# A change to a kernel

A Trainium2 kernel in raw Bass. Each change is traced through the code before it is run; then its result is given, and at the end why.

## The inputs

From the reference program:

~~~python
D_MODEL = 1024
BATCH = 1
SEQ = 256
DEPTH = 2
N_MEM = 256
HEAD_DIM = 64
SWA_HEADS = 8
SWA_KV_HEADS = 2
SWA_GROUP = SWA_HEADS // SWA_KV_HEADS
WINDOW = 128
SB_HEADS = 8
SB_BLOCK = 128
HGRN_HEAD_DIM = 128
HGRN_HEADS = D_MODEL // HGRN_HEAD_DIM
HGRN_CHUNK = 32
XA_HEADS = 4
XA_HEAD_DIM = D_MODEL // XA_HEADS
D_FF = 128 * ((8 * D_MODEL // 3 + 127) // 128)
CONV_WIDTH = 3
ROPE_THETA = 10000.0
EPS = 1e-6
N_EVEN = (DEPTH + 1) // 2
N_ODD = DEPTH // 2
SWA_Q_W = SWA_HEADS * HEAD_DIM
SWA_KV_W = SWA_KV_HEADS * HEAD_DIM
SB_W = SB_HEADS * HEAD_DIM
AB_IN = SWA_Q_W + 2 * SWA_KV_W + 3 * SB_W
AB_OUT = SWA_Q_W + SB_W
N_MIXERS = 2
POOL_WINDOWS = (2, 4, 8, 16)
POOL_GROUPS = len(POOL_WINDOWS)
POOL_GROUP_DIM = D_MODEL // POOL_GROUPS
N_HEADS = 16
N_KV_GROUPS = 4
HEADS_PER_GROUP = N_HEADS // N_KV_GROUPS
HEAD_DIM_2 = D_MODEL // N_HEADS
Q_DIM = N_HEADS * HEAD_DIM_2
KV_DIM = N_KV_GROUPS * HEAD_DIM_2
N_BRANCHES = 3
CMP_STRIDE = 16
CMP_BLOCK = 2 * CMP_STRIDE
def setup_inputs(seed=0):
    out = dict(first_inputs(seed))
    for name, value in second_inputs(seed + 1).items():
        if name != "x":
            out[name + "_2"] = value
    return out
def setup_inputs(seed=0):
    import zlib
    import numpy as np
    out = dict(_drawn_inputs(seed))
    spreads = {}
    factors = {'norm_cross': 8.0,
     'norm_mem': 5.31,
     'swa_q_norm': 5.954,
     'swa_k_norm': 7.579,
     'hgrn_o_norm': 3.441,
     'xa_q_norm': 8.0,
     'xa_k_norm': 7.681,
     'nsa_pe_k_2': 23.017,
     'nsa_pe_v_2': 3.737,
     'swa_sinks': 8.0}
    for name, (base, spread) in spreads.items():
        noise = np.random.default_rng([zlib.crc32(name.encode()), seed]).standard_normal(out[name].shape)
        drawn = base * np.exp(spread * noise) if base else spread * noise
        out[name] = __import__('jax').numpy.asarray(drawn.astype(out[name].dtype))
    for name, factor in factors.items():
        out[name] = (out[name] * factor).astype(out[name].dtype)
    return out
~~~

## The kernel

This version passes the check below. Parts that the changes do not touch are left out, as marked.

~~~python
from contextlib import ExitStack
import concourse.bass as bass
import numpy as np
from concourse import mybir
F32 = mybir.dt.float32
F32R = mybir.dt.float32r
I32 = mybir.dt.int32
U32 = mybir.dt.uint32
ALU = mybir.AluOpType
ACT = mybir.ActivationFunctionType
AX = mybir.AxisListType.X
P = 128
T = 256
D = 1024
NB = D // P
BLK = T
SLOT = 16 * P
QUARTERS = 4
BANKS = 3
RAWS = 6
DEPTH = 4
# ... lines 22 to 24 left out
HALF = MOE_FF // 2
ALPHA = 4.0 ** 0.25
NCMP = 15
MASKED = -1.0e30
HG_LEVELS = 7
# ... lines 30 to 41 left out
    for layer in range(2):
# ... lines 43 to 61 left out
PHASES, PER_EXPERT, SLOTS = plan()
ARENA = 53184
FIRST = SLOTS - 8 * PER_EXPERT
AHEAD = 3
STREAM = SLOTS + DEPTH
CONST = {}
# ... lines 68 to 84 left out
def build(nc, stream, x_in, mem_in, pos_in, params, consts, stage_consts, w1_in, out):
    ctx = ExitStack()
    with ctx:
# ... lines 88 to 90 left out
        def sb(name, cols, dt=F32):
            at = used[0]
# ... lines 93 to 96 left out
        def over(name, first, cols, dt=F32, skip=0):
            return nc.alloc_sbuf_tensor_at(name, [P, cols], dt, offset=placed[first] + skip * 4)
        def sem(name):
            return ctx.enter_context(nc.semaphore(name))
        raw = [sb(f"raw{i}", SLOT) for i in range(RAWS)]
# ... lines 102 to 106 left out
        ahi = sb("ahi", HALF * BLK, F32R)
        alo = sb("alo", HALF * BLK, F32R)
        hf = sb("hf", NB * BLK)
# ... lines 110 to 112 left out
        stage = sb("stage", 1024)
        zero = sb("zero", P, F32R)
        small = sb("small", 640)
        idx = sb("idx", 16, U32)
        few = sb("few", 1, I32)
# ... lines 118 to 123 stand in the diff
        def C(name, a=0, n=None):
            at, size = CONST[name]
            return const[:, at + a:at + (size if n is None else a + n)]
        def R(name, a=0, n=1):
            return par[:, PARAM[name][0] + a:PARAM[name][0] + a + n]
        def W(block, n=1):
            return work[:, block * BLK:(block + n) * BLK]
        def Wc(col, n):
# ... lines 132 to 134 left out
        def banks(b, n=2):
            return ps[:, b:b + n, :].rearrange("p b c -> p (b c)")
        def r3(ap, b):
            return ap.rearrange("p (b c) -> p b c", b=b)
        raw_loaded = [sem(f"raw_loaded{i}") for i in range(RAWS)]
        hi_ready = sem("hi_ready")
        lo_ready = [sem(f"lo_ready{i}") for i in range(RAWS)]
        slot_used = sem("slot_used")
        banks_drained = sem("banks_drained")
# ... lines 144 to 147 left out
        dve_step = sem("dve_step")
        act_step = sem("act_step")
# ... lines 150 to 153 left out
        stage_loaded = sem("stage_loaded")
# ... lines 155 to 165 left out
        h_ready = sem("h_ready")
# ... lines 167 to 179 left out
        v_turned = sem("v_turned")
        v_copied = sem("v_copied")
# ... lines 182 to 194 left out
        cs_ready = sem("cs_ready")
        d_ready = sem("d_ready")
        a_ready = sem("a_ready")
# ... lines 198 to 203 stand in the diff
        hg_d = sem("hg_d")
        hg_e = sem("hg_e")
        hg_x = sem("hg_x")
        hg_s = sem("hg_s")
        hg_a = sem("hg_a")
        hg_o = sem("hg_o")
        hg_osq = sem("hg_osq")
        hg_gate = sem("hg_gate")
        hg_osum = sem("hg_osum")
        hg_orstd = sem("hg_orstd")
# ... lines 214 to 260 left out
        FEW_TAKE = 24 * BLK
# ... lines 262 to 268 left out
        PROBS = [Wc(10752, 1024), Wc(11776, 1024), hf[:, 0:1024]]
        MEAN_BANK = (4, 0, 3, 0)
        STATS = (0, 32, 576)
        PT = [probs_t[:, 1024 * i:1024 * (i + 1)] for i in range(2)]
        ROPED = (0, 2, 4, 6, 12, 16)
        ROPE_BANK = (3, 4, 5, 6, 0, 1)
# ... lines 275 to 281 stand in the diff
        def key_tiles(kind, qt):
            return 1 if kind != "xa" and qt == 0 else 2
        def units(kind):
# ... lines 285 to 288 left out
            return [(0, qt, 0) for qt in range(2)]
        def hi_at(g, odd=0):
            return (g + odd * PER_EXPERT) % DEPTH
# ... lines 292 to 297 stand in the diff
                    body(pair * 2 + odd, odd)
        def wait_lo(eng, g, e=0):
            eng.wait_ge(lo_ready[g % RAWS], e * (PER_EXPERT // RAWS) + (g // RAWS + 1))
# ... lines 301 to 304 left out
        def _(sp):
            sp.dma_start(x[:, :], x_in).then_inc(x_loaded, 16)
            sp.dma_start(const[:, :], consts).then_inc(params_loaded, 16)
            sp.dma_start(par[:, :], params).then_inc(params_loaded, 16)
# ... lines 309 to 323 stand in the diff
            sp.wait_ge(out_stored, 16 * QUARTERS)
        @block.gpsimd
        def _(pool):
            def split_lo(g, e=0, odd=0):
                pool.wait_ge(hi_ready, e * PER_EXPERT + (g + 1))
                nc.gpsimd.tensor_tensor(wlo[g % RAWS][:, :], raw[g % RAWS][:, :], whi[hi_at(g, odd)][:, :].bitcast(F32),
                                        ALU.subtract).then_inc(lo_ready[g % RAWS], 1)
# ... lines 331 to 342 left out
        def _(act):
            chain = [0]
            def link(ins):
                chain[0] += 1
                ins.then_inc(act_step, 1)
                act.wait_ge(act_step, chain[0])
            def split_hi(g, e=0, odd=0):
                act.wait_ge(raw_loaded[g % RAWS], e * (16 * PER_EXPERT // RAWS) + 16 * (g // RAWS + 1))
                if g >= DEPTH:
                    act.wait_ge(slot_used, e * PER_EXPERT + (g - DEPTH + 1))
                nc.scalar.activation(whi[hi_at(g, odd)][:, :], raw[g % RAWS][:, :], ACT.Copy).then_inc(hi_ready, 1)
            def split_phase(name, then=None):
                ph = PHASES[name]
                for s in range(ph.n):
                    split_hi(ph.g + s + DEPTH)
                    if then is not None and s in then:
                        then[s]()
# ... lines 360 to 420 left out
            act.dma_start(stage[:, :], stage_consts[STAGE["attn"]]).then_inc(stage_loaded, 16)
# ... lines 422 to 424 left out
            def swa_rstd():
                act.wait_ge(head_sums, 1)
                link(nc.scalar.activation(W(23, 5), banks(3, 3)[:, 0:5 * BLK], ACT.Ln, scale=1.0 / 64, bias=C("eps6")))
                nc.scalar.activation(W(23, 5), W(23, 5), ACT.Exp, scale=-0.5).then_inc(head_rstd, 1)
            split_phase("ab_in", {3: swa_rstd})
            softmax_act("swa", SWA_U)
            for st in range(5):
                if st < 4:
# ... lines 433 to 436 left out
                    nc.scalar.activation(SB_T[u % 2], SB_T[u % 2], ACT.Ln, bias=1.0).then_inc(soft_ready, 1)
                if st >= 1:
                    u = st - 1
                    act.wait_ge(d_ready, u + 1)
                    at_least(act, sb_pv_done, u - 1)
                    nc.scalar.activation(PT[u % 2], PROBS[u % 3], ACT.Exp).then_inc(a_ready, 1)
            xa_act(0, "ab_out")
            norm_act(3, D, 1e-6)
            ffn_act(0, True)
            act.dma_start(stage[:, :], stage_consts[STAGE["hgrn"]]).then_inc(stage_loaded, 16)
# ... lines 447 to 471 stand in the diff
            ffn_act(1, True)
            split_phase("pool")
            norm_act(8, D, 1e-5)
            act.dma_start(stage[:, :], stage_consts[STAGE["nsa"]]).then_inc(stage_loaded, 16)
# ... lines 476 to 488 left out
            nc.scalar.activation(Wc(10240, 480), Wc(10240, 480), ACT.Exp).then_inc(cmp_exp, 1)
# ... lines 490 to 493 left out
            nc.scalar.activation(small[:, 504:506], small[:, 504:506], ACT.Exp).then_inc(top2_exp, 1)
            act.wait_ge(x_turned, 1)
            nc.scalar.activation(FEW_TOK, banks(3, 4), ACT.Copy).then_inc(x_tokens, 1)
            def few_keep_hi(e, j):
                act.wait_ge(few_turned, e * (2 * HALF) + (j + 1))
                nc.scalar.activation(few_act(ahi, j % HALF), ps[:, 7, 0:P], ACT.Copy).then_inc(few_act_hi, 1)
# ... lines 500 to 539 left out
        def _(pe):
# ... lines 541 to 559 left out
            def proj_pe(name, h, then=None):
                ph = PHASES[name]
                for s in range(ph.n):
                    proj_slot(ph, s, h=h)
                    if then is not None and s in then:
                        then[s]()
# ... lines 566 to 607 left out
            def turn(dst, src):
                return nc.tensor.transpose(dst, src, C("ident"))
            def softmax_pe(kind, u0, o0, q_at, k_at, v_at, cmp=None):
                us = units(kind)
                branches = 2 if kind == "nsa" else 1
                for step in range(len(us) + 3):
                    if step < len(us):
# ... lines 615 to 618 left out
                        for h in range(4):
                            for last_c, (q, kk) in zip((False, True) if kind == "xa" else (True,), zip(q_at(g, h, qt), k_at(g, h, br))):
                                at = place(kind, h)
# ... lines 622 to 634 left out
                    if step >= 3:
# ... lines 636 to 644 left out
                        for h in range(4):
                            at = 2 * place(kind, h)
# ... lines 647 to 653 left out
                            half = 64 * (h % 2)
# ... lines 655 to 665 left out
            def xa_pe(layer, h):
                proj_pe(f"kv{layer}", h, {1: lambda: norm_pe(layer * 4 + 2)})
                def turn_values():
                    pe.wait_ge(banks_drained, PHASES[f"kv{layer}"].e + PHASES[f"kv{layer}"].n)
                    for tt in range(2):
                        for b in range(8):
                            n = tt * 8 + b
                            last = turn(ps[:, 4 + n // 4, (n % 4) * P:(n % 4 + 1) * P], W(8 + b)[:, tt * P:(tt + 1) * P])
                    last.then_inc(v_turned, 1)
                def head_sums_of(squares_at, src, heads, bank):
                    pe.wait_ge(xa_squares, 5 * layer + squares_at)
                    for n in heads:
                        for b in range(2):
                            last = mm(ps[:, bank + n // 2, (n % 2) * 256:(n % 2 + 1) * 256], C("ones"),
# ... lines 680 to 686 stand in the diff
                                             3: lambda: head_sums_of(5, hf, (2, 3), 6)})
                pe.wait_ge(heads_ready, 2 + layer)
                softmax_pe("xa", XA_U[layer], XA_O[layer],
# ... lines 690 to 692 left out
                proj_pe(f"o{layer}", h + 2)
# ... lines 694 to 712 left out
            pe.wait_ge(banks_drained, PHASES["ab_in"].e + PHASES["ab_in"].n)
# ... lines 714 to 725 left out
            for st in range(6):
# ... lines 727 to 746 left out
                if st >= 2:
# ... lines 748 to 750 left out
                    at_least(pe, o_drained, o - 1)
# ... lines 752 to 755 left out
                    last.then_inc(sb_pv_done, 1)
            proj_pe("ab_out", 2, {1: lambda: norm_pe(1)})
            xa_pe(0, 3)
# ... lines 759 to 791 stand in the diff
                o = lambda t: ps[:, h // 2, (h % 2) * 256 + t * P:(h % 2) * 256 + (t + 1) * P]
# ... lines 793 to 804 stand in the diff
            ffn_pe(1, 12)
            ph = PHASES["pool"]
            wait_lo(pe, ph.g)
            hi, lo = whi[hi_at(ph.g)], wlo[ph.g % RAWS]
            pe.wait_ge(banks_drained, ph.e)
            for g in range(4):
                pe.wait_ge(h_ready, QUARTERS * 12 + g + 1)
# ... lines 812 to 817 left out
                last.then_inc(pool_ps if g < 3 else slot_used, 1)
            layer_norm_pe(0, lambda c: pe.wait_ge(pool_added, c + 1) if c < 3 else pe.wait_ge(banks_drained, ph.e + 1))
            ffn_pe(2, 14)
            layer_norm_pe(1, lambda c: pe.wait_ge(acc_drained, QUARTERS * 2 + c + 1))
            e_nsa = PHASES["nsa_in"].e
            def group_copies():
                pe.wait_ge(banks_drained, e_nsa + 6)
# ... lines 825 to 861 left out
            mm(ps[:, 3, 0:60], C("rot"), small[:, 288:348], start=True, stop=True).then_inc(cmp_rot, 1)
            pe.wait_ge(cmp_roped, 1)
            for qt in range(2):
                for h in range(16):
                    g, rows = h // 4, slice(64 * (h % 2), 64 * (h % 2) + 64)
                    at = (qt * 8 + h // 2) * NCMP
# ... lines 868 to 871 left out
            for n, b0 in enumerate((12, 16)):
                for g in range(4):
                    last = mm(ps[:, 2 * n + g // 2, (g % 2) * 256:(g % 2 + 1) * 256], C(f"dup{g % 2}"), W(b0 + g // 2),
                              start=True, stop=True)
            last.then_inc(dup_ready, 1)
            for n, b0 in enumerate((14, 18)):
                for tt in range(2):
                    for b in range(2):
                        last = turn(ps[:, 6 + n, (tt * 2 + b) * P:(tt * 2 + b + 1) * P], W(b0 + b)[:, tt * P:(tt + 1) * P])
# ... lines 881 to 887 stand in the diff
                    last = turn(ps[0:NCMP, 2 * n + h // 4, (h % 4) * P:(h % 4 + 1) * P],
                                Wc(10240 + ((head % 2) * 16 + (n % 2) * 8 + head // 2) * NCMP, NCMP))
            last.then_inc(cmp_turned, 1)
# ... lines 891 to 898 left out
            layer_norm_pe(2, lambda c: pe.wait_ge(banks_drained, PHASES["nsa_out"].e + c + 1))
            for b in range(NB):
                if b % 2 == 0:
                    pe.wait_ge(x_ready, QUARTERS * 2 + b // 2 + 1)
                mm(ps[0:8, 0, 0:BLK], R("router", b * 8, 8), xb(b), start=(b == 0), stop=(b == NB - 1)).then_inc(logits_t, 1)
# ... lines 904 to 929 left out
            def few_gu(gu, s, e, j):
# ... lines 931 to 934 left out
                for c in range(NB):
                    at = slice(c * P, (c + 1) * P)
# ... lines 937 to 1019 left out
        def _(dve):
            chain, order = [0], [dve_step]
            V = nc.vector
            def step(ins):
                chain[0] = chain[0] + 1
                ins.then_inc(order[0], 1)
            def sync():
                dve.wait_ge(order[0], chain[0])
            def link(ins):
                step(ins)
                sync()
            def split_lo(g, e=0, odd=0):
                dve.wait_ge(hi_ready, e * PER_EXPERT + (g + 1))
                V.tensor_tensor(wlo[g % RAWS][:, :], raw[g % RAWS][:, :], whi[hi_at(g, odd)][:, :].bitcast(F32),
                                ALU.subtract).then_inc(lo_ready[g % RAWS], 1)
            def drain(ph, s, write):
                dve.wait_ge(slot_used, ph.g + s + 1)
                write((ph.g + s) % BANKS, s).then_inc(banks_drained, 1)
            def proj_copy(name, b0, then=None):
                ph = PHASES[name]
                for s in range(ph.n):
                    drain(ph, s, lambda bank, s: V.tensor_copy(Wc(s * 512 + b0 * BLK, 512), ps[:, bank, :]))
                    if then is not None and s in then:
                        then[s]()
                    split_lo(ph.g + s + AHEAD)
                dve.wait_ge(banks_drained, ph.e + ph.n)
# ... lines 1046 to 1066 left out
            def staged(*stages):
                done = {}
                for t in range(QUARTERS + len(stages) - 1):
                    for j, stage_of in enumerate(stages):
                        c = t - j
                        if 0 <= c < QUARTERS:
                            if j:
                                dve.wait_ge(order[0], done[j - 1, c])
                            stage_of(c)
                            done[j, c] = chain[0]
            def to_hi(src):
                return lambda c: step(V.tensor_copy(q4(hh, c), q4(src, c)))
            def to_lo(src):
                return lambda c: V.tensor_tensor(q4(hl, c), q4(src, c), q4(hh, c).bitcast(F32), ALU.subtract).then_inc(h_ready, 1)
            def split_h(src):
                staged(to_hi(src), to_lo(src))
# ... lines 1083 to 1095 left out
            def layer_norm(i, g_at, last=False):
# ... lines 1097 to 1103 left out
                def scale(c):
# ... lines 1105 to 1119 left out
            def softmax_dve(kind, u0, o0, scale, mask, o_blocks):
                us = units(kind)
                branches = 2 if kind == "nsa" else 1
                for st in range(len(us) + 3):
# ... lines 1124 to 1141 left out
                    if 1 <= st <= len(us):
# ... lines 1143 to 1149 left out
                        if kind == "nsa":
                            at = 64 + qt * 48 + g * 12
# ... lines 1152 to 1220 left out
            def split_act(s, f):
                at = slice(s * BLK, (s + 1) * BLK)
                link(V.tensor_copy(ahi[:, at], f))
                V.tensor_tensor(alo[:, at], f, ahi[:, at].bitcast(F32), ALU.subtract).then_inc(act_ready, 1)
            def xa(layer, before):
# ... lines 1226 to 1232 left out
                dve.wait_ge(h_ready, QUARTERS * (3 + 6 * layer))
# ... lines 1234 to 1239 left out
                def query_squares(s):
                    if s == 0:
                        dve.wait_ge(h_ready, QUARTERS * (4 + 6 * layer))
                    dve.wait_ge(banks_drained, e0 + s + 1)
                    V.tensor_tensor(q4(hf, s), W(16 + 2 * s, 2), W(16 + 2 * s, 2), ALU.mult).then_inc(xa_squares, 1)
                def scale_heads(heads, blk, gain, r, after):
                    dve.wait_ge(xa_rstd, 3 * layer + after)
                    for h in heads:
                        for c in range(2):
                            ins = V.scalar_tensor_tensor(out=W(blk + 2 * h + c), in0=W(blk + 2 * h + c), scalar=R(gain, 2 * layer + c),
# ... lines 1250 to 1256 stand in the diff
                    if s == 0:
                        keep_values()
                    if s == 2:
                        scale_heads(range(4), 0, "xa_k", 46, 1)
                proj_copy(f"q{layer}", 16, {s: lambda s=s: after_slot(s) for s in range(4)})
# ... lines 1262 to 1267 left out
            def attention_whole(outputs):
                dve.wait_ge(o_drained, outputs)
                V.memset(small[:, 639:640], 0.0).then_inc(h_ready, QUARTERS)
# ... lines 1271 to 1318 left out
            for st in range(6):
                if st < 4:
# ... lines 1321 to 1323 left out
                    V.tensor_tensor(r3(PROBS[u % 3], 2), r3(banks(0), 2), stage[:, 512:1024].unsqueeze(1).to_broadcast([P, 2, 512]),
                                    ALU.add).then_inc(z_masked, 1)
                if 1 <= st < 5:
# ... lines 1327 to 1329 left out
                    V.scalar_tensor_tensor(out=t, in0=z, scalar=0.0, in1=t, op0=ALU.max, op1=ALU.add).then_inc(sp_ready, 1)
                    dve.wait_ge(cs_ready, u + 1)
                    V.tensor_tensor(z, z, banks(2), ALU.subtract).then_inc(d_ready, 1)
# ... lines 1333 to 1342 left out
            link(V.tensor_tensor(small[:, 408:416], R("lb", 0, 8), R("lb", 8, 8), ALU.max))
            step(V.tensor_tensor(small[:, 400:408], R("lb", 0, 8), small[:, 408:416], ALU.subtract))
            V.tensor_tensor(small[:, 408:416], R("lb", 8, 8), small[:, 408:416], ALU.subtract).then_inc(hg_lb, 1)
            dve.wait_ge(hg_lb_exp, 1)
# ... lines 1347 to 1428 stand in the diff
            pad = 16
            sums = [Wc(4352 * i, NB * (pad + BLK)).rearrange("p (b t) -> p b t", b=NB) for i in range(2)]
            for i in range(2):
                step(V.memset(sums[i][:, :, 0:pad], 0.0))
            dve.wait_ge(stage_loaded, 48)
            xp = x[:, :].rearrange("p (b t) -> p b t", b=NB)
# ... lines 1435 to 1448 left out
            for g in range(4):
                if g < 3:
                    dve.wait_ge(pool_ps, g + 1)
                else:
                    dve.wait_ge(slot_used, PHASES["pool"].g + 1)
# ... lines 1454 to 1496 left out
            rope(small[:, 288:348], ps[:, 3, 0:60], 4, C("cend_cos"), C("cend_sin"), small[:, 348:408]).then_inc(cmp_roped, 1)
# ... lines 1498 to 1509 left out
            V.tensor_tensor(rows_of(pc), rows_of(pc), wide(small[:, 512:544]), ALU.subtract).then_inc(cmp_shifted, 1)
# ... lines 1511 to 1514 left out
            for n in range(4):
                odd, qt = n // 2, n % 2
                rows = small[:, 544 + 8 * n:552 + 8 * n]
                step(V.scalar_tensor_tensor(out=rows, in0=rows, scalar=C("cmp_any", qt, 1),
                                            in1=small[:, 64 + qt * 48 + odd * 3:64 + qt * 48 + odd * 3 + 43:6],
                                            op0=ALU.mult, op1=ALU.mult))
            sync()
# ... lines 1522 to 1528 stand in the diff
                ins = V.tensor_copy(r3(Wc(PCT[n // 2], 2048)[0:NCMP, :], 8)[:, :, (n % 2) * P:(n % 2 + 1) * P],
                                    banks(2 * n)[0:NCMP, :].rearrange("p (h t) -> p h t", h=8))
                if n < 3:
                    step(ins)
            ins.then_inc(cmp_ready, 1)
            softmax_dve("nsa", NSA_U, NSA_O, 64 ** -0.5, lambda qt: stage[:, qt * 256:(qt + 1) * 256], lambda g: (2 * g, 2))
# ... lines 1535 to 1538 left out
            dve.wait_ge(logits_t, NB)
# ... lines 1540 to 1549 left out
            V.tensor_tensor(small[:, 504:506], small[:, 465:474:8], small[:, 464:473:8], ALU.subtract).then_inc(top2_diff, 1)
# ... lines 1551 to 1568 left out
            with dve.If(few_flag(dve)):
                def take_of(n):
                    at, place_at = FEW_TAKE + n * P, 448 + (n % 2) * 8 + n // 2
# ... lines 1572 to 1591 left out
                def few_keep_lo(e, j):
                    at = slice(j % HALF * P, (j % HALF + 1) * P)
                    dve.wait_ge(few_act_hi, e * (2 * HALF) + (j + 1))
                    V.tensor_tensor(alo[:, at], ps[:, 7, 0:P], ahi[:, at].bitcast(F32), ALU.subtract).then_inc(act_ready, 1)
                def add_y(e, r):
                    half = slice(1024 * r, 1024 * (r + 1))
# ... lines 1598 to 1686 left out
def _constants():
# ... lines 1688 to 1712 left out
    for lv in range(1, HG_LEVELS + 1):
        half = P >> lv
# ... lines 1715 to 1723 left out
    for layer in range(2):
# ... lines 1725 to 1735 left out
def kernel(**inputs):
# ... lines 1737 to 1739 left out
    stream = _stream(v)
# ... lines 1741 to 1769 left out
~~~

## The check

Each version is built for the chip and then run in the instruction-level simulator with its race detector on. The run must end, and the outputs must be finite and agree with the reference within bounds. A version can fail by a data race, a semaphore race, a deadlock, NaN or inf, wrong values, a read of memory that it has not written, or a refusal by the build. The simulator fills memory that was never written with NaN and refuses most reads of bytes that still belong to an earlier tile. The race detector takes semaphore waits and drains, with what follows from them, as order. Queue order serves between TensorE's matmuls and transposes, except in the row-tile case below; on another engine it does not order a compute instruction's write after an earlier compute instruction's read, whatever the distance. It also counts as data races, when nothing orders them, two engines on one PSUM bank and 32-partition quadrant, reads included; two matmuls from different row tiles of one tiling mode into one bank and quadrant; and two Pool instructions in which different Q7 cores both read or both write the same 16 partitions, the cores being counted from each operand's start partition. A wait on an engine's compute instruction covers its earlier compute instructions. Most reads of SBUF or PSUM bytes last written under another tensor's name are refused, padding included.

## Change 1, to the kernel above

~~~diff
--- before.py
+++ after.py
@@ -118,6 +118,8 @@
         work = sb("work", 52 * BLK)
         probs_t = over("probs_t", "ahi", 2048)
         hg_values = over("hg_values", "ahi", 2048)
+        hg_d0 = over("hg_d0", "ahi", 2048, skip=2048)
+        hg_d1 = over("hg_d1", "ahi", 2048, skip=4096)
         rope_tmp = over("rope_tmp", "alo", 4 * BLK)
         ps = ctx.enter_context(nc.psum_tensor("ps", [P, 8, 512], F32))
         assert used[0] <= nc.sbuf_base, (used[0], nc.sbuf_base)
@@ -198,6 +200,10 @@
         sb_pv_done = sem("sb_pv_done")
         hg_lb = sem("hg_lb")
         hg_lb_exp = sem("hg_lb_exp")
+        hg_lb_ready = sem("hg_lb_ready")
+        hg_scan = sem("hg_scan")
+        hg_turned = sem("hg_turned")
+        hg_kept = sem("hg_kept")
         hg_sig = sem("hg_sig")
         hg_kf = sem("hg_kf")
         hg_log = sem("hg_log")
@@ -275,7 +281,12 @@
         CMP_GROUPS = 7
         CMP_COLS = (20 * BLK, 24 * BLK)
         PCT = (2048, 8192)
-        HG_D = [W(16, 8), hf[:, :]]
+        HG_D = [hg_d0[:, :], hg_d1[:, :], hf[:, :]]
+        HG_ROUNDS = ["diag", 7, 0, 1, 2, 3, 4, 5, 6]
+        HG_OUT = [W((2 * s + 8) if s < 4 else (2 * s - 8 if s < 8 else 2 * s), 2) for s in range(16)]
+        halves = lambda t, half: t.rearrange("p (n t) -> p n t", t=2 * half)
+        hg_tiles = lambda t: t.rearrange("p (h n t) -> p h n t", h=8, n=2)
+        HG_A = W(40, 12).rearrange("p (h n t) -> p h n t", h=8, n=3)
         SB_T = [Wc(4608 + 1024 * i, 1024) for i in range(2)]
         def place(kind, h):
             return h if kind == "xa" else (h % 2) * 2 + h // 2
@@ -292,6 +303,9 @@
         def at_least(eng, s, value):
             if not (isinstance(value, int) and value <= 0):
                 eng.wait_ge(s, value)
+        def source_of(g):
+            s = g - PHASES["hg_in"].g
+            return g + 4 if 0 <= s < 4 else (g - 4 if 4 <= s < 8 else g)
         def expert_pairs(eng, body):
             with eng.Fori(0, EXPERTS // 2) as pair:
                 for odd in range(2):
@@ -309,15 +323,19 @@
             sp.dma_start(Wc(10752, 256).bitcast(I32), pos_in).then_inc(positions_loaded, 16)
             for k in range(RAWS):
                 sp.dma_start(raw[k][:, :], stream[k]).then_inc(raw_loaded[k], 16)
-            def load(i, k):
-                sp.wait_ge(slot_used, i * RAWS + (k + 1))
-                sp.dma_start(raw[k][:, :], stream[i * RAWS + (k + RAWS)]).then_inc(raw_loaded[k], 16)
-            rounds = (STREAM - RAWS) // RAWS
+            def load(g, source):
+                sp.wait_ge(slot_used, g + (1 - RAWS))
+                sp.dma_start(raw[g % RAWS][:, :], stream[source]).then_inc(raw_loaded[g % RAWS], 16)
+            looped = (FIRST + RAWS - 1) // RAWS * RAWS
+            for g in range(RAWS, looped):
+                load(g, source_of(g))
+            rounds = (STREAM - looped) // RAWS
             with sp.Fori(0, rounds) as i:
                 for k in range(RAWS):
-                    load(i, k)
-            for k in range(STREAM - RAWS - rounds * RAWS):
-                load(rounds, k)
+                    sp.wait_ge(slot_used, i * RAWS + (looped + k + 1 - RAWS))
+                    sp.dma_start(raw[k][:, :], stream[i * RAWS + (looped + k)]).then_inc(raw_loaded[k], 16)
+            for g in range(looped + rounds * RAWS, STREAM):
+                load(g, g)
             for c in range(QUARTERS):
                 sp.wait_ge(x_ready, QUARTERS * 3 + c + 1)
                 sp.dma_start(out[:, c * 512:(c + 1) * 512], x[:, c * 512:(c + 1) * 512]).then_inc(out_stored, 16)
@@ -447,25 +465,59 @@
             norm_act(4, D, 1e-6)
             act.wait_ge(hg_lb, 1)
             nc.scalar.activation(small[:, 416:432], small[:, 400:416], ACT.Exp).then_inc(hg_lb_exp, 1)
-            e_hg = PHASES["hg_in"].e
+            hg = PHASES["hg_in"]
             def gates_of_f():
-                act.wait_ge(banks_drained, e_hg + 8)
+                act.wait_ge(banks_drained, hg.e + 4)
                 nc.scalar.activation(W(32, 8), W(8, 8), ACT.Sigmoid, scale=-1.0)
                 nc.scalar.activation(W(8, 8), W(8, 8), ACT.Sigmoid).then_inc(hg_sig, 1)
-            def log_decay():
-                act.wait_ge(hg_kf, 1)
-                nc.scalar.activation(W(8, 8), W(8, 8), ACT.Ln).then_inc(hg_log, 1)
-            split_phase("hg_in", {8: gates_of_f, 10: log_decay})
-            for lv in range(HG_LEVELS + 1):
-                act.wait_ge(hg_d, lv + 1)
-                if lv:
-                    link(nc.scalar.activation(HG_D[lv % 2], HG_D[lv % 2], ACT.Abs))
-                nc.scalar.activation(HG_D[lv % 2], HG_D[lv % 2], ACT.Exp, scale=-1.0 if lv else 1.0).then_inc(hg_e, 1)
-            act.wait_ge(banks_drained, e_hg + 16)
+            def log_decays():
+                act.wait_ge(hg_sig, 1)
+                act.wait_ge(hg_lb_ready, 1)
+                for h in range(8):
+                    ins = nc.scalar.activation(HG_D[0][:, h * BLK:(h + 1) * BLK], W(8 + h), ACT.Ln,
+                                               scale=small[:, 440 + h:441 + h], bias=small[:, 432 + h:433 + h])
+                ins.then_inc(hg_log, 1)
+                act.wait_ge(hg_log, 1)
+                nc.scalar.activation(HG_D[1], HG_D[0], ACT.Exp).then_inc(hg_e, 1)
+            def decay_factors(k):
+                act.wait_ge(hg_d, k - 1)
+                d = HG_D[k % 3]
+                if HG_ROUNDS[k] == 0:
+                    nc.scalar.activation(hg_tiles(d)[:, :, 0, :], hg_tiles(d)[:, :, 0, :], ACT.Exp)
+                    nc.scalar.activation(hg_tiles(d)[:, :, 1, :], hg_tiles(W(8, 8))[:, :, 1, :], ACT.Exp).then_inc(hg_e, 1)
+                else:
+                    nc.scalar.activation(d, d, ACT.Exp).then_inc(hg_e, 1)
+            for s in range(hg.n):
+                if s >= 8:
+                    act.wait_ge(slot_used, hg.g + s + 1)
+                    act.wait_ge(banks_drained, hg.e + s)
+                    nc.scalar.activation(HG_OUT[s], ps[:, (hg.g + s) % BANKS, :], ACT.Copy).then_inc(banks_drained, 1)
+                split_hi(hg.g + s + DEPTH)
+                if s == 3:
+                    gates_of_f()
+                if s == 4:
+                    log_decays()
+                if s == 9:
+                    act.wait_ge(hg_s, 3)
+                    nc.scalar.activation(HG_A[:, :, 1, :], r3(banks(4), 8), ACT.Copy).then_inc(hg_a, 1)
+                if 6 <= s <= 13 and s != 8:
+                    decay_factors(s - 4 if s < 8 else s - 5)
+                if 10 <= s <= 13:
+                    j = s - 10
+                    act.wait_ge(hg_turned, j + 1)
+                    nc.scalar.activation(r3(hg_values[:, :], 2)[:, :, j * 256:(j + 1) * 256], r3(ps[:, 3, :], 2), ACT.Copy).then_inc(hg_kept, 1)
+            act.wait_ge(banks_drained, hg.e + hg.n)
             nc.scalar.activation(W(24, 8), W(24, 8), ACT.Silu).then_inc(hg_gate, 1)
-            act.wait_ge(hg_osum, 1)
-            link(nc.scalar.activation(W(8, 8), banks(4, 4), ACT.Ln, scale=1.0 / 128, bias=C("eps6")))
-            nc.scalar.activation(W(8, 8), W(8, 8), ACT.Exp, scale=-0.5).then_inc(hg_orstd, 1)
+            for c in range(QUARTERS):
+                act.wait_ge(hg_o, c + 1)
+                nc.scalar.activation(hf[:, c * 512:(c + 1) * 512], ps[:, c, :], ACT.Square).then_inc(hg_osq, 1)
+            for c in range(QUARTERS):
+                act.wait_ge(hg_osum, c + 1)
+                chain[0] += 1
+                nc.scalar.activation(W(8 + 2 * c, 2), ps[:, 4 + c, :], ACT.Ln, scale=1.0 / 128, bias=C("eps6")).then_inc(act_step, 1)
+            for c in range(QUARTERS):
+                act.wait_ge(act_step, chain[0] - 3 + c)
+                nc.scalar.activation(W(8 + 2 * c, 2), W(8 + 2 * c, 2), ACT.Exp, scale=-0.5).then_inc(hg_orstd, 1)
             act.dma_start(stage[:, :], stage_consts[STAGE["pool"]]).then_inc(stage_loaded, 16)
             xa_act(1, "hg_out")
             norm_act(7, D, 1e-6)
@@ -680,7 +732,7 @@
                                       src[:, (2 * n + b) * BLK:(2 * n + b + 1) * BLK], start=(b == 0), stop=(b == 1))
                     last.then_inc(xa_sums, 1)
                 def key_sums():
-                    pe.wait_ge(v_copied, 2 + 2 * layer)
+                    pe.wait_ge(v_copied, 2 + layer)
                     head_sums_of(1, W(32, 8), range(4), 4)
                 proj_pe(f"q{layer}", h + 1, {0: turn_values, 1: key_sums,
                                              2: lambda: head_sums_of(3, hf, (0, 1), 6),
@@ -759,33 +811,39 @@
             norm_pe(3)
             ffn_pe(0, 6)
             norm_pe(4)
-            def hg_turn_values():
-                pe.wait_ge(banks_drained, PHASES["hg_in"].e + 12)
+            hg = PHASES["hg_in"]
+            def hg_turn_values(j):
+                pe.wait_ge(banks_drained, hg.e + 9 + j)
+                at_least(pe, hg_kept, j)
                 for tt in range(2):
-                    for b in range(8):
-                        n = tt * 8 + b
-                        last = turn(ps[:, 4 + n // 4, (n % 4) * P:(n % 4 + 1) * P], W(16 + b)[:, tt * P:(tt + 1) * P])
-                last.then_inc(v_turned, 1)
-            proj_pe("hg_in", 7, {12: hg_turn_values})
-            pe.wait_ge(banks_drained, PHASES["hg_in"].e + PHASES["hg_in"].n)
-            def hg_scores(bank, lhs, rhs, tiles):
+                    for b in range(2):
+                        last = turn(ps[:, 3, (tt * 2 + b) * P:(tt * 2 + b + 1) * P], W(16 + 2 * j + b)[:, tt * P:(tt + 1) * P])
+                last.then_inc(hg_turned, 1)
+            def hg_scores(k):
+                lv, d = HG_ROUNDS[k], HG_D[k % 3]
+                pairs = [(0, 1)] if lv == 0 else [(0, 0), (1, 1)]
+                if k == 0:
+                    pe.wait_ge(hg_kf, 1)
+                    pe.wait_ge(banks_drained, hg.e + 8)
+                else:
+                    pe.wait_ge(hg_x, k)
+                    pe.wait_ge(hg_a, k)
                 for h in range(8):
-                    for n, tt in enumerate(tiles):
-                        col = h * len(tiles) + n
-                        last = mm(ps[:, bank + col // 4, (col % 4) * P:(col % 4 + 1) * P], lhs(h, tt[0]), rhs(h, tt[1]), start=True, stop=True)
+                    for n, (ks, qs) in enumerate(pairs):
+                        keys = W(32 + h) if lv in ("diag", 7) else d[:, h * BLK:(h + 1) * BLK]
+                        queries = W(h) if lv == "diag" else d[:, h * BLK:(h + 1) * BLK]
+                        col = h * len(pairs) + n
+                        last = mm(ps[:, 4 + col // 4, (col % 4) * P:(col % 4 + 1) * P], keys[:, ks * P:(ks + 1) * P],
+                                  queries[:, qs * P:(qs + 1) * P], start=True, stop=True)
                 last.then_inc(hg_s, 1)
-            pe.wait_ge(hg_kf, 1)
-            hg_scores(0, lambda h, t: W(32 + h)[:, t * P:(t + 1) * P], lambda h, t: W(h)[:, t * P:(t + 1) * P], [(0, 0), (1, 1)])
-            for lv in range(HG_LEVELS + 1):
-                pe.wait_ge(hg_x, lv + 1)
-                if lv == 0:
-                    pe.wait_ge(v_copied, 3)
-                else:
-                    pe.wait_ge(hg_a, lv)
-                both = lambda h, t: HG_D[lv % 2][:, h * BLK + t * P:h * BLK + (t + 1) * P]
-                hg_scores(4 - 4 * (lv % 2), both, both, [(0, 1)] if lv == 0 else [(0, 0), (1, 1)])
-            pe.wait_ge(hg_a, HG_LEVELS + 2)
-            pe.wait_ge(v_copied, 3)
+            def after_hg_slot(s):
+                hg_scores(s - 7)
+                if 9 <= s <= 12:
+                    hg_turn_values(s - 9)
+            proj_pe("hg_in", 7, {s: lambda s=s: after_hg_slot(s) for s in range(7, hg.n)})
+            pe.wait_ge(banks_drained, hg.e + hg.n)
+            pe.wait_ge(hg_a, len(HG_ROUNDS))
+            pe.wait_ge(hg_kept, 4)
             A = lambda h, n: Wc(10240 + h * 384 + n * P, P)
             V = lambda h, t: hg_values[:, t * 1024 + h * P:t * 1024 + (h + 1) * P]
             for h in range(8):
@@ -793,12 +851,14 @@
                 mm(o(0), V(h, 0), A(h, 0), start=True, stop=True)
                 mm(o(1), V(h, 0), A(h, 1), start=True, stop=False)
                 last = mm(o(1), V(h, 1), A(h, 2), start=False, stop=True)
-            last.then_inc(hg_o, 1)
-            pe.wait_ge(hg_osq, 1)
-            for h in range(8):
-                last = mm(ps[:, 4 + h // 2, (h % 2) * 256:(h % 2 + 1) * 256], C("ones"), hf[:, h * BLK:(h + 1) * BLK],
-                          start=True, stop=True)
-            last.then_inc(hg_osum, 1)
+                if h % 2 == 1:
+                    last.then_inc(hg_o, 1)
+            for c in range(QUARTERS):
+                pe.wait_ge(hg_osq, c + 1)
+                for h in range(2):
+                    last = mm(ps[:, 4 + c, h * 256:(h + 1) * 256], C("ones"), hf[:, c * 512 + h * 256:c * 512 + (h + 1) * 256],
+                              start=True, stop=True)
+                last.then_inc(hg_osum, 1)
             proj_pe("hg_out", 8, {1: lambda: norm_pe(5)})
             xa_pe(1, 9)
             norm_pe(7)
@@ -881,7 +941,7 @@
             last.then_inc(v_turned, 1)
             pe.wait_ge(cmp_probs, 1)
             pe.wait_ge(dup_copied, 2)
-            pe.wait_ge(v_copied, 5)
+            pe.wait_ge(v_copied, 4)
             for n in range(4):
                 for h in range(8):
                     head = (n // 2) * 8 + h
@@ -1250,7 +1310,7 @@
                                                          in1=W(r + h), op0=ALU.mult, op1=ALU.mult)
                     return ins
                 def keep_values():
-                    dve.wait_ge(v_turned, 2 + 2 * layer)
+                    dve.wait_ge(v_turned, 2 + layer)
                     V.tensor_copy(W(24, 8), banks(4, 4)).then_inc(v_copied, 1)
                 def after_slot(s):
                     query_squares(s)
@@ -1347,82 +1407,95 @@
             link(V.tensor_tensor(small[:, 440:448], small[:, 416:424], small[:, 424:432], ALU.add))
             link(V.reciprocal(small[:, 440:448], small[:, 440:448]))
             link(V.tensor_tensor(small[:, 432:440], small[:, 424:432], small[:, 440:448], ALU.mult))
-            link(V.tensor_scalar(small[:, 440:448], small[:, 432:440], -1.0, 1.0, ALU.mult, ALU.add))
-            def keys_and_decays():
+            V.tensor_scalar(small[:, 440:448], small[:, 432:440], -1.0, 1.0, ALU.mult, ALU.add).then_inc(hg_lb_ready, 1)
+            dve.wait_ge(h_ready, QUARTERS * 7)
+            link(V.memset(hf[:, :], 1.0))
+            step(V.memset(hf[:, 0:NB * BLK:P], 0.0))
+            step(V.memset(W(40, 12), 0.0))
+            hg = PHASES["hg_in"]
+            b, q, key = W(8, 8), W(0, 8), W(32, 8)
+            def hg_keys():
                 dve.wait_ge(hg_sig, 1)
+                dve.wait_ge(hg_lb_ready, 1)
                 for h in range(8):
-                    step(V.tensor_scalar(W(32 + h), W(32 + h), small[:, 440 + h:441 + h], None, ALU.mult))
-                    ins = V.tensor_scalar(W(8 + h), W(8 + h), small[:, 440 + h:441 + h], small[:, 432 + h:433 + h], ALU.mult, ALU.add)
-                    if h < 7:
-                        step(ins)
+                    ins = V.tensor_scalar(W(32 + h), W(32 + h), small[:, 440 + h:441 + h], None, ALU.mult)
                 ins.then_inc(hg_kf, 1)
-                dve.wait_ge(h_ready, QUARTERS * 7)
-                link(V.memset(hf[:, :], 1.0))
-                link(V.memset(hf[:, 0:NB * BLK:P], 0.0))
-                step(V.memset(W(40, 12), 0.0))
             def scan_decays():
                 dve.wait_ge(hg_log, 1)
-                link(V.tensor_tensor_scan(W(8, 8), hf[:, :], W(8, 8), 0.0, ALU.mult, ALU.add))
-            def values_and_first_decays():
-                dve.wait_ge(v_turned, 3)
-                V.tensor_copy(hg_values[:, :], banks(4, 4)).then_inc(v_copied, 1)
-                decays(0)
-                decays(1)
-            A = W(40, 12).rearrange("p (h n t) -> p h n t", h=8, n=3)
-            tiles = lambda t: t.rearrange("p (h n t) -> p h n t", h=8, n=2)
-            b, q, key = W(8, 8), W(0, 8), W(32, 8)
-            halves = lambda t, half: t.rearrange("p (n t) -> p n t", t=2 * half)
-            def keep(lv, n, bank):
-                dve.wait_ge(hg_s, n)
-                mask = stage[:, lv * P:(lv + 1) * P].bitcast(I32)
+                sync()
+                V.tensor_tensor_scan(W(8, 8), hf[:, :], HG_D[0], 0.0, ALU.mult, ALU.add).then_inc(hg_scan, 1)
+            def decays(k):
+                lv, d = HG_ROUNDS[k], HG_D[k % 3]
+                dve.wait_ge(hg_scan, 1)
+                dve.wait_ge(hg_e, 1)
+                if k >= 4:
+                    dve.wait_ge(hg_s, k - 2)
+                if lv == 0:
+                    V.tensor_tensor(hg_tiles(d)[:, :, 0, :], hg_tiles(b)[:, :, 0, P - 1:P].to_broadcast([P, 8, P]),
+                                    hg_tiles(b)[:, :, 0, :], ALU.subtract).then_inc(hg_d, 1)
+                else:
+                    half = P >> lv
+                    middle = halves(b, half)[:, :, half - 1:half].to_broadcast([P, NB * BLK // (2 * half), half])
+                    step(V.tensor_tensor(halves(d, half)[:, :, 0:half], middle, halves(b, half)[:, :, 0:half], ALU.subtract))
+                    V.tensor_tensor(halves(d, half)[:, :, half:2 * half], halves(b, half)[:, :, half:2 * half], middle,
+                                    ALU.subtract).then_inc(hg_d, 1)
+            def weigh(k):
+                lv, d = HG_ROUNDS[k], HG_D[k % 3]
+                half = P >> lv if lv else P
+                dve.wait_ge(hg_e, k)
+                if lv == 7:
+                    dve.wait_ge(banks_drained, hg.e + 8)
+                else:
+                    step(V.tensor_tensor(halves(d, half)[:, :, 0:half], halves(d, half)[:, :, 0:half], halves(key, half)[:, :, 0:half],
+                                         ALU.mult))
+                V.tensor_tensor(halves(d, half)[:, :, half:2 * half], halves(d, half)[:, :, half:2 * half],
+                                halves(q, half)[:, :, half:2 * half], ALU.mult).then_inc(hg_x, 1)
+            def keep(k):
+                lv = HG_ROUNDS[k]
+                if lv == 0:
+                    return
+                at = 0 if lv == "diag" else lv
+                dve.wait_ge(hg_s, k + 1)
+                at_least(dve, hg_a, k)
+                mask = stage[:, at * P:(at + 1) * P].bitcast(I32)
                 for tt in range(2):
-                    ins = V.copy_predicated(A[:, :, 2 * tt, :], mask.unsqueeze(1).to_broadcast([P, 8, P]),
-                                            tiles(banks(bank, 4))[:, :, tt, :])
+                    ins = V.copy_predicated(HG_A[:, :, 2 * tt, :], mask.unsqueeze(1).to_broadcast([P, 8, P]),
+                                            hg_tiles(banks(4, 4))[:, :, tt, :])
                     if tt == 0:
                         step(ins)
                 ins.then_inc(hg_a, 1)
-            def decays(lv):
-                d = HG_D[lv % 2]
-                if lv == 0:
-                    step(V.tensor_tensor(tiles(d)[:, :, 0, :], tiles(b)[:, :, 0, P - 1:P].to_broadcast([P, 8, P]),
-                                         tiles(b)[:, :, 0, :], ALU.subtract))
-                    V.tensor_copy(tiles(d)[:, :, 1, :], tiles(b)[:, :, 1, :]).then_inc(hg_d, 1)
-                else:
-                    half = P >> lv
-                    V.tensor_tensor(halves(d, half), halves(b, half),
-                                    halves(b, half)[:, :, half - 1:half].to_broadcast([P, NB * BLK // (2 * half), 2 * half]),
-                                    ALU.subtract).then_inc(hg_d, 1)
-            proj_copy("hg_in", 0, {8: keys_and_decays, 11: scan_decays, 13: values_and_first_decays})
+            for s in range(hg.n):
+                if s < 8:
+                    drain(hg, s, lambda bank, s: V.tensor_copy(HG_OUT[s], ps[:, bank, :]))
+                if s == 4:
+                    hg_keys()
+                if s == 5:
+                    scan_decays()
+                if 7 <= s <= 14:
+                    weigh(s - 6)
+                if s == 8:
+                    dve.wait_ge(stage_loaded, 32)
+                    sync()
+                if s >= 8:
+                    keep(s - 8)
+                if s in (6, 7):
+                    decays(s - 4)
+                if 9 <= s <= 13:
+                    decays(s - 5)
+                split_lo(hg.g + s + AHEAD)
+            keep(8)
+            def gated(c):
+                dve.wait_ge(hg_o, c + 1)
+                step(V.scalar_tensor_tensor(out=W(16 + 2 * c, 2), in0=ps[:, c, :], scalar=R("o_norm"), in1=W(24 + 2 * c, 2),
+                                            op0=ALU.mult, op1=ALU.mult))
+            def normed(c):
+                dve.wait_ge(hg_orstd, c + 1)
+                step(V.tensor_tensor(W(16 + 2 * c, 2), W(16 + 2 * c, 2), W(8 + 2 * c, 2), ALU.mult))
+            dve.wait_ge(hg_gate, 1)
+            for c in range(QUARTERS):
+                gated(c)
             sync()
-            dve.wait_ge(stage_loaded, 32)
-            for lv in range(HG_LEVELS + 2):
-                if lv <= HG_LEVELS:
-                    half = P >> lv if lv else P
-                    e_ = xk = HG_D[lv % 2]
-                    dve.wait_ge(hg_e, lv + 1)
-                    step(V.tensor_tensor(halves(xk, half)[:, :, 0:half], halves(e_, half)[:, :, 0:half],
-                                         halves(key, half)[:, :, 0:half], ALU.mult))
-                    V.tensor_tensor(halves(xk, half)[:, :, half:2 * half], halves(e_, half)[:, :, half:2 * half],
-                                    halves(q, half)[:, :, half:2 * half], ALU.mult).then_inc(hg_x, 1)
-                if lv == 0:
-                    keep(0, 1, 0)
-                if lv == 1:
-                    dve.wait_ge(hg_s, 2)
-                    V.tensor_copy(A[:, :, 1, :], r3(banks(4), 8)).then_inc(hg_a, 1)
-                elif lv > 1:
-                    dve.wait_ge(hg_a, lv)
-                    keep(lv - 1, lv + 1, 4 - 4 * ((lv - 1) % 2))
-                if lv + 2 <= HG_LEVELS:
-                    dve.wait_ge(hg_s, lv + 2)
-                    decays(lv + 2)
-            dve.wait_ge(hg_o, 1)
-            link(V.tensor_copy(W(16, 8), banks(0, 4)))
-            V.tensor_tensor(hf[:, :], W(16, 8), W(16, 8), ALU.mult).then_inc(hg_osq, 1)
-            dve.wait_ge(hg_gate, 1)
-            dve.wait_ge(hg_orstd, 1)
-            link(V.tensor_tensor(W(16, 8), W(16, 8), W(8, 8), ALU.mult))
-            link(V.scalar_tensor_tensor(out=W(16, 8), in0=W(16, 8), scalar=R("o_norm"), in1=W(24, 8), op0=ALU.mult, op1=ALU.mult))
-            split_h(W(16, 8))
+            staged(normed, to_hi(W(16, 8)), to_lo(W(16, 8)))
             xa(1, "hg_out")
             rms_norm(7, x, "norm_ffn", 8)
             conv_ffn(1, 1, 1.0)
@@ -1522,7 +1595,7 @@
             V.tensor_tensor(rows_of(pc), rows_of(pc), wide(small[:, 544:576]), ALU.mult).then_inc(cmp_probs, 1)
             dve.wait_ge(dup_ready, 2)
             V.tensor_copy(W(20, 8), banks(0, 4)).then_inc(dup_copied, 1)
-            dve.wait_ge(v_turned, 5)
+            dve.wait_ge(v_turned, 4)
             V.tensor_copy(W(28, 4), banks(6, 2)).then_inc(v_copied, 1)
             dve.wait_ge(cmp_turned, 1)
             for n in range(4):
~~~

### Trace

1. The diff, in order.
- Tensors `hg_d0` and `hg_d1` are laid over `ahi` at columns 2048 and 4096, 2048 columns each.
- Semaphores `hg_lb_ready`, `hg_scan`, `hg_turned`, `hg_kept` are added.
- `HG_D` becomes three buffers; `HG_ROUNDS`, `HG_OUT`, `HG_A` are added.
- `source_of` swaps the stream order of `hg_in` slots 0–3 and 4–7; SP's load loop is unrolled up to `looped`.
- ACT: new gates, logs, decay factors, drains of slots 8–15, copies from bank 3, squares of banks 0–3, Ln/Exp by quarter.
- PE: scores into banks 4–7 inside the projection, turns into bank 3, `hg_o` and `hg_osum` by quarter; its `v_copied` targets drop, as do DVE's `v_turned` targets.
- DVE: drains of slots 0–7, `weigh`/`keep`/`decays`, then `gated` and `normed`.

2. Overlays. `hg_d1` ends 6144 columns after the start of `ahi`. `HALF` comes from a left-out line, so whether 6144 stays inside `ahi` plus `alo` cannot be summed here. First use is the ACT Ln into `HG_D[0]` after `banks_drained >= hg.e + 4`, past the earlier FFN on PE. It is written under the new name before it is read. Nothing printed contradicts it.

3. Loads. For s=0, `source_of` gives g+4 (the f columns), and `HG_OUT[0]` is `W(8,2)`. For s=4 it gives g-4, and `HG_OUT[4]` is `W(0,2)`, the queries. For s=8 it is `W(16,2)`, and s=15 gives `W(30,2)`. In the dynamic loop the wait `i * RAWS + (looped + k + 1 - RAWS)` equals g+1-RAWS for g = looped+6i+k. The tail loads follow. Each g is loaded once.

4. Counts. The hgrn turn no longer increments `v_turned` or `v_copied`, so cross attention of layer 1 waits for 3 and the later copy for 4. `2 + layer` gives 2 and 3. These agree.

5. Do two engines incrementing `banks_drained` race? ACT at s≥8 first waits `banks_drained >= hg.e + s`. DVE therefore finishes its eight before ACT's first, and ACT's own are serial. PE waits for `hg.e + hg.n` before going on. `hg_a` is likewise serial: DVE brings it to 2; ACT waits `hg_s >= 3`, which PE reaches only after `hg_a >= 2`; `keep(3)` waits `hg_a >= 3`.

6. First rounds. After slot 3, ACT computes the sigmoids; at s=4 it writes the logs, then `HG_D[1]`, making `hg_e` 1. DVE s=4 makes the keys, and s=5 scans after `hg_log` and `sync()`, so the hf memsets are complete. `decays(2)` writes hf tile 0 after `hg_scan`; ACT fills tile 1 from `W(8,8)` after `hg_d >= 1`. Round 1 (level 7) uses plain keys and exp(log f) times q at odd positions, which is right since half is 1 and the key factor is exp(0).

7. Does a buffer return too early? `decays(4)` rewrites `HG_D[1]` after `hg_s >= 2`, meaning scores 0 and 1 are done. `decays(5)` rewrites hf after `hg_s >= 3`. `decays(8)` rewrites hf again after `hg_s >= 6`. `decays(3)` rewrites `HG_D[0]` after `hg_scan` and `hg_e >= 1`, both its readers. Each closes on its wait.

8. Deadlock, a middle trip. After slot 10 PE needs `hg_x >= 3` (DVE s=9) and `hg_a >= 3` (ACT s=9, needing `hg_s >= 3` after slot 9). The turn for j=1 needs `hg_kept >= 1` from ACT s=10, which first needs `hg_d >= 4` from DVE s=10 `decays(5)`; that needs `hg_s >= 3` and `hg_e >= 4`, both available. After slot 15, scores 8 need `keep(7)` at DVE s=15, which waits `hg_s >= 8`, reached after slot 14. No cycle appears.

9. Banks 3 to 7 during the projection. PE rewrites 4–7 only after `hg_a >= k`, when the reader has finished. Round 2 occupies banks 4 and 5, and ACT reads exactly those. Bank 3 is rewritten after `hg_kept >= j`. Slot banks 0–2 have one draining engine each. These are ordered.

10. Banks 0 to 3 in the output. PE writes head pair c into bank c (`ps[:, h // 2, ...]`) and increments `hg_o` after each odd head. Two readers follow. ACT:
`act.wait_ge(hg_o, c + 1)` then `activation(hf[...], ps[:, c, :], ACT.Square)`.
DVE: `dve.wait_ge(hg_o, c + 1)` then `scalar_tensor_tensor(out=W(16 + 2 * c, 2), in0=ps[:, c, :], ...)`.
Is something else ordering them? Before `gated(0)` DVE waits `hg_gate >= 1`. That increment sits on the Silu, which ACT issues before the Square loop, so it covers no Square. DVE waits on neither `hg_osq` nor `hg_osum` before `gated`; `hg_orstd` is waited for only in `normed`, after all four reads. In the other direction, ACT's Square waits only on `hg_o`; nothing from `gated` reaches it.

11. For c=0, once `hg_o` is 1 and the Silu is done, ACT and DVE may both read bank 0 on all 128 partitions. The same holds for c=1, 2 and 3. The Trainium skill's PSUM page says ScalarE and VectorE reads together on one bank and quadrant raise a collision and mostly return wrong data, and the check counts reads. The old code had only DVE read these banks, copying to `W(16,8)` and squaring from there. The suspicion stands.

12. Remaining tail. ACT writes hf after `hg_o`, which follows PE's last read of hf in round 8. The four Ln increments make the target `chain[0] - 3 + c` name the c-th Ln. PE's sums in bank 4+c are read by ACT alone. `staged(normed, to_hi, to_lo)` still gives four `h_ready`. The new pointer scale and bias on the Ln are forms the Trainium skill's ScalarE page allows.

13. Weighing. Loads, counts, round buffers and progress all close on printed waits; the overlay extent rests on an unseen constant. The fault met is the pair of unordered reads of PSUM banks 0–3 by ACT's Square and DVE's `gated`. No semaphore separates them on any schedule. The forecast is a data race by PSUM bank conflict.

Verdict before the run: it fails with a data race (chance of passing: 4 in 100).

### Result

The version failed with a data race.

~~~text
PsumBankConflict: PSUM bank conflict (core 0): Activation READ(ps) and the earlier DVE READ(ps) both use PSUM bank 0, partitions 0-31, and nothing orders them: the earlier instruction is DVE instruction #601 and engine Activation is only synchronized with DVE instructions through #600.
Prior Instruction I-29535 : DVE TensorScalarPtr wait:S[hg_o]>=1 out=[dt.float32@work_79_set+4096:[[13312, 128], [1, 512]]] in=[dt.float32@ps_set:[[4096, 128], [1, 512]], dt.float32@par_73_set+74:[[811, 128], [1, 1]], dt.float32@work_79_set+6144:[[13312, 128], [1, 512]]] op0=AluOpType.mult reverse0=False op1=AluOpType.mult reverse1=False apply_transpose=False is_tensor_scalar_addr=False is_scalar_tensor_tensor=True is_tensor_tensor_scan=False negate_second_output=False  update:S[dve_step]++1
Current Instruction I-1503 : ACT Activation wait:S[hg_o]>=1 out=[dt.float32@hf_70_set:[[2048, 128], [1, 512]]] in=[dt.float32@ps_set:[[4096, 128], [1, 512]], 0, 1, 0] func=ActivationFunctionType.Square  update:S[hg_osq]++1
  F
~~~

## Trying a fix

Steps 10 and 11 found this: DVE #601 is `gated(0)` reading `ps[:, 0, :]`, the Activation READ is the c=0 Square, and both wait only `hg_o>=1`. Making `gated` wait for `hg_osq` orders every pair, and each Square already implies its `hg_o` count.

~~~diff
--- before.py
+++ after.py
@@ -1486,5 +1486,5 @@
             keep(8)
             def gated(c):
-                dve.wait_ge(hg_o, c + 1)
+                dve.wait_ge(hg_osq, c + 1)
                 step(V.scalar_tensor_tensor(out=W(16 + 2 * c, 2), in0=ps[:, c, :], scalar=R("o_norm"), in1=W(24 + 2 * c, 2),
                                             op0=ALU.mult, op1=ALU.mult))
~~~

Square c now finishes before `gated(c)` reads bank c, for all four banks, and PE's writes are covered through the same wait. The Squares need nothing from `gated`, so no cycle arises; ACT alone increments `hg_osq`, to four. No space changes. The `sync()` before `staged` still ends all four reads before `hg_out` can write these banks. Remaining risk is a wrong value or an overlay fault later in the run that this conflict hid. Chance of passing: 86 in 100.

The patched version passed the check.

The run confirms that ordering DVE's read after the Square of the same bank removes the conflict on all four banks and that no later check fails; the patched version was not run on a chip. The patch cures the fault. It gives up any overlap of `gated(c)` with the Square of bank c, while `gated(c)` may still run beside the Square of a later bank.

## Why change 1 failed

The deciding rule is the check's own, that two engines on one PSUM bank and quadrant need an order even when both only read, and the Trainium skill's PSUM page measures such overlapping ScalarE and VectorE reads. The failing version can thus give wrong results on a chip. Before the change DVE alone read these banks, by `V.tensor_copy(W(16, 8), banks(0, 4))`, and squared the copy in `W(16, 8)`.

The trace in hindsight. The trace's forecast was right, and steps 10 and 11 decided it.

One sentence of step 9 is false: it gives slot banks 0–2 one draining engine each, but `(hg.g + s) % BANKS` brings every one of them round to both engines, DVE for slots 0 to 7 and ACT for slots 8 to 15. Its conclusion still holds, because ACT waits for `banks_drained` to reach `hg.e + s` before each of its drains.

Step 2 rested on a left-out line for the size of `ahi`. That the patched version passed with the same overlays settles that doubt for the check. It settles nothing about the chip.

To carry over. When a change lets a second engine access a PSUM bank and 32-partition quadrant, look for waits that order the two accesses, even when both are reads; a shared wait on the producing matmul orders neither against the other.
